# A change to a kernel

A Trainium2 kernel in Tile. Each change is traced through the code before it is run; then its result is given, and at the end why.

## The inputs

From the reference program:

~~~python
D_MODEL = 1024
BATCH = 1
SEQ = 1024
DEPTH = 1
DEC_BATCH = 8
DEC_SEQ = 1
PAST_LEN = 8192
PAGE_SIZE = 128
D_SSM = D_MODEL // 2
GROUP = 16
N_GROUPS = D_SSM // GROUP
P_STATE = 64
D_CONV = D_MODEL // 2
CONV_W = 31
D_FF = -(-8 * D_MODEL // (3 * 256)) * 256
D_IN = D_SSM + 2 * D_CONV + 2 * D_MODEL
DT_MIN = 1e-3
DT_MAX = 1e-1
EPS = 1e-6
kernel_name = "s5_conformer_gated_hybrid_step"
_first_inputs = setup_inputs
_narrow_inputs = setup_inputs
~~~

The reference program's inputs, by name, type and shape:

~~~text
x_prompt: float32 [1, 1024, 1024]
x_sample: float32 [8, 1, 1024]
state_ssm_re: float32 [1, 8, 32, 64]
state_ssm_im: float32 [1, 8, 32, 64]
state_conv: float32 [1, 8, 30, 512]
g_mix: float32 [1, 1024]
w_in: float32 [1, 1024, 3584]
ssm_a_re: float32 [1, 32, 64]
ssm_a_im: float32 [1, 32, 64]
ssm_log_dt: float32 [1, 32]
ssm_b_re: float32 [1, 32, 64, 16]
ssm_b_im: float32 [1, 32, 64, 16]
ssm_c_re: float32 [1, 32, 16, 64]
ssm_c_im: float32 [1, 32, 16, 64]
ssm_d: float32 [1, 512]
w_glu: float32 [1, 512, 2048]
conv_w: float32 [1, 31, 512]
conv_b: float32 [1, 512]
conv_ln_g: float32 [1, 512]
conv_ln_b: float32 [1, 512]
w_pw: float32 [1, 512, 1024]
w_out: float32 [1, 1024, 1024]
g_ffn: float32 [1, 1024]
w_ff_in: float32 [1, 1024, 5632]
w_ff_out: float32 [1, 2816, 1024]
g_final: float32 [1024]
~~~

## The kernel

This version passes the check below. Parts that the changes do not touch are left out, as marked.

~~~python
from contextlib import ExitStack
import concourse.bass as bass
import concourse.tile as tile
from concourse import bass_isa
from concourse import mybir
from concourse.masks import make_identity
from concourse._compat import with_exitstack
F32 = mybir.dt.float32
F32R = mybir.dt.float32r
BF16 = mybir.dt.bfloat16
F16 = mybir.dt.float16
I32 = mybir.dt.int32
AF = mybir.ActivationFunctionType
ALU = mybir.AluOpType
MUL, ADD, SUB, MAXI, MINI = ALU.mult, ALU.add, ALU.subtract, ALU.max, ALU.min
P = 128
D = 1024
G = 32
NS = 64
TOK = 1032
# ... lines 21 to 27 left out
RMAX = bass_isa.ReduceOp.max
# ... lines 29 to 31 left out
class S5:
    def __init__(self, tc, pool, ps, ins, zi):
        self.tc, self.nc, self.sp, self.ps, self.zi, self.ident = tc, tc.nc, pool, ps, zi, zi[:, :P]
        self.tp = self.bp = None
        self.E, self.M, self.Q, self.cosi, self.st, self.kv = {}, {}, {}, {}, {}, {}
        (self.sre, self.sim, self.a_re, self.a_im, self.log_dt, self.b_re, self.b_im,
         self.c_re, self.c_im, self.d) = ins
    def t(self, shape, name, tag=None, bufs=1, dt=F32):
        pool = {"~": self.tp, "^": self.kp}.get(name[0], self.sp if self.bp is None else self.bp)
        name = name.lstrip("~^")
        return pool.tile(shape, dt, name=name, tag=tag or name, bufs=bufs)
    def exp(self, out, x, n):
        V = self.nc.vector
        xc = self.t([P, n], "~ex_x", bufs=1)
# ... lines 46 to 60 left out
        V = self.nc.vector
# ... lines 62 to 81 left out
    def load_b(self, dma):
        self.cn = []
        for i, c in enumerate((self.c_re, self.c_im)):
            t = self.t([P, 4, 2, NS], "^cn", tag="W", bufs=2)
            src = c[0].rearrange("(q g) c p -> (g c) q p", q=4)
# ... lines 87 to 102 left out
    def prep_a(self):
        nc, V, A, T = self.nc, self.nc.vector, self.nc.scalar, self.nc.tensor
        ident = self.ident
        for m in range(4):
            self.nc.gpsimd.dma_start(self.kvd[m][:, :, 0:7].rearrange("c g l d -> (c g) (l d)"), self.zi[:, P:240])
        ps = self.ps.tile([P, 512], F32, name="pa", tag="ms")
# ... lines 109 to 112 left out
        are, aim = aa[:, 0], aa[:, 1]
# ... lines 114 to 142 left out
        cs = self.t([P, 2, n], "~cs")
# ... lines 144 to 156 left out
        pw = self.t([P, 2, 9, G], "~pw")
# ... lines 158 to 165 left out
        self.pw = pw
        self.are, self.aim, self.cs = are, aim, cs
    def prep_b(self):
        nc, V, A, T = self.nc, self.nc.vector, self.nc.scalar, self.nc.tensor
        are, aim, cs, pw = self.are, self.aim, self.cs, self.pw
# ... lines 171 to 214 left out
        for k in range(4):
# ... lines 216 to 222 left out
            lo, hi = slice(0, w), slice(w, 2 * w)
# ... lines 224 to 230 left out
    def prep_c(self):
        nc, V, A, T = self.nc, self.nc.vector, self.nc.scalar, self.nc.tensor
        ident = self.ident
# ... lines 234 to 256 left out
        V = self.nc.vector
# ... lines 258 to 268 left out
    def coef_w(self, m):
        nc, V, A, T = self.nc, self.nc.vector, self.nc.scalar, self.nc.tensor
        kv = self.t([P, 8, 16], "^kv", bufs=1)
        for h in range(2):
            b = 2 * m + h
            gs = slice(4 * b, 4 * b + 4)
# ... lines 275 to 291 left out
    def coef_m(self, m):
        SY = self.nc.sync
# ... lines 294 to 297 left out
        SY.dma_start(M, bass.AP(tensor=k.tensor, offset=k.offset, ap=[[16, 8], [1920, 16], [240, 8], [1, P]]))
    def coef_p(self, m):
        V, A, SY = self.nc.vector, self.nc.scalar, self.nc.sync
        pc = self.t([P, 3, 4, 8, 16], "^pc", bufs=1)
        sl = slice(4 * m, 4 * m + 4)
# ... lines 303 to 323 left out
    def s1(self, b, U):
        A, T = self.nc.scalar, self.nc.tensor
        E = self.E.pop(b)
        Xf = self.t([P, 4, 136], "X", tag="XY", bufs=6)
        Y = self.t([P, 4, 136], "Y", tag="XY", bufs=6)[:, :, :P]
        X = Xf[:, :, :P]
        self.st[b] = (X, Y, U, Xf)
# ... lines 331 to 339 left out
    def s2(self, b):
        V = self.nc.vector
        X, Y = self.st[b][:2]
# ... lines 343 to 350 left out
    def s3(self, b, gy_dma):
        nc, V, A, T = self.nc, self.nc.vector, self.nc.scalar, self.nc.tensor
        gs = slice(4 * b, 4 * b + 4)
        X, Y, U, Xf = self.st.pop(b)
# ... lines 355 to 364 left out
        gy = self.t([P, 4, 136], "gy", bufs=1)
        Qf = Q.rearrange("p g k c -> p g (k c)")
        for h in range(2):
            py = self.ps.tile([P, 512], F32, name="py", tag="ms")
            for g in range(2):
                o = py[:, g * 136:g * 136 + 136]
                T.matmul(o, Qf[:, 2 * h + g], H[:, 2 * h + g], start=True, stop=False)
                T.matmul(o, M[:, 4 * (b % 2) + 2 * h + g], U[:, 2 * h + g, 8:144], start=False, stop=True)
            A.copy(Xf[:, 2 * h:2 * h + 2].rearrange("p g n -> p (g n)"), py[:, :272])
        A.activation(gy, Xf, AF.Square)
        V.scalar_tensor_tensor(gy, gy, GELU_A / GELU_B, Xf, ADD, MUL)
        A.activation(gy, gy, AF.Sigmoid, scale=GELU_B)
        V.tensor_tensor(gy, gy, Xf, MUL)
        gy_dma(b, gy)
    def finish(self, rep, imp, res, ims):
        nc, V, A, T = self.nc, self.nc.vector, self.nc.scalar, self.nc.tensor
        ps = self.ps.tile([P, 512], F32, name="pf", tag="ms")
        T.transpose(ps[:G, :P], self.hf, self.ident)
        fo = self.t([G, P], "fo", tag="XY", bufs=6)
        A.copy(fo, ps[:G, :P])
# ... lines 385 to 388 left out
        V.tensor_tensor(hn, self.h0[:, 0], self.er.to_broadcast([P, 8, G]), MUL)
        V.tensor_tensor(h2, self.h0[:, 1], self.ei[:, 0:1].to_broadcast([P, 8, G]), MUL)
        V.tensor_tensor(hn, hn, h2, ADD)
        V.tensor_tensor(hn, hn, self.xs.rearrange("p g s -> p s g"), ADD)
        ps = self.ps.tile([P, 512], F32, name="pf2", tag="ms")
        hv = hn.rearrange("p s g -> p (s g)")
        for q_ in range(2):
            T.transpose(ps[:, q_ * P:(q_ + 1) * P], hv[:, q_ * P:(q_ + 1) * P], self.ident)
        so = self.t([P, 2, P], "so", tag="XY", bufs=6)
        A.copy(so.rearrange("p q n -> p (q n)"), ps[:, :256])
        nc.sync.dma_start(res[0].rearrange("(q s) g p -> (s g) q p", q=2), so[:, :, 0:64])
        nc.sync.dma_start(ims[0].rearrange("(q s) g p -> (s g) q p", q=2), so[:, :, 64:128])
EPS = 1e-6
CH = 344
DFF = 2816
# ... lines 404 to 407 left out
PW_ONE = 1065353216.0
@with_exitstack
def hybrid_step(ctx: ExitStack, tc: tile.TileContext, x_prompt, x_sample, state_ssm_re, state_ssm_im,
                state_conv, g_mix, w_in, ssm_a_re, ssm_a_im, ssm_log_dt, ssm_b_re, ssm_b_im,
                ssm_c_re, ssm_c_im, ssm_d, w_glu, conv_w, conv_b, conv_ln_g, conv_ln_b, w_pw, w_out,
                g_ffn, w_ff_in, w_ff_out, g_final,
                y_p, y_s, re_p, im_p, conv_p, re_s, im_s, conv_s):
    nc = tc.nc
    V, A, T, GP, SY = nc.vector, nc.scalar, nc.tensor, nc.gpsimd, nc.sync
    w_in, w_glu, w_pw, w_out = w_in[0], w_glu[0], w_pw[0], w_out[0]
    w_ff_in, w_ff_out = w_ff_in[0], w_ff_out[0]
    xk = x_prompt[0].rearrange("(j k) d -> k j d", k=8)
# ... lines 420 to 426 stand in the diff
    ud = [dp.tile([2, 8, 16, 8, P], F32, name=f"ud{i}") for i in range(2)]
    uds = [dp.tile([2, 16, 8, 8], F32, name=f"uds{i}") for i in range(2)]
    gd = dp.tile([512, 8, P], F32, name="gd")
    gds = dp.tile([512, 8], F32, name="gds")
    kvd = dp.tile([4, 16, 8, 15, 16], F32, name="kvd")
    uid = [0]
    def nm(s):
        uid[0] += 1
        return f"{s}_{uid[0]}"
    def sa(name, shape=(P, TOK), dt=F32):
        return pa.tile(list(shape), dt, name=nm(name), tag="a")
    def sb(name, shape=(P, TOK), dt=F32, tag="b"):
        return (pm if tag == "mg" else pb).tile(list(shape), dt, name=nm(name), tag=tag, bufs=NBT[tag])
    def hp():
        return tc.high_priority(offset=HPO)
    def c3(ap):
        return ap.rearrange("p (c n) -> p c n", c=3)
    def wdma(src, r0, kt, c0):
        with hp():
            raw = wp.tile([P, kt, P], F32, name=nm("wr"), tag="wr")
            SY.dma_start(raw, src[r0:r0 + kt * P, c0:c0 + P].rearrange("(t p) m -> p t m", p=P))
        return raw
    def wsplit(raw, hi, lo, parts=1):
        with hp():
            A.copy(hi, raw)
            n = raw.shape[1] // parts
            for i in range(parts):
                sl = slice(i * n, (i + 1) * n)
# ... lines 455 to 479 stand in the diff
            n = raw.shape[1] // parts
            for i in range(parts):
                sl = slice(i * n, (i + 1) * n)
                V.scalar_tensor_tensor(lo[:, sl], raw[:, sl], s, hi[:, sl], MUL, SUB)
# ... lines 484 to 499 stand in the diff
        hi, lo = w
        n = len(acts)
        for k in range(n):
            ah, al = acts[k]
            for i, (ww, aa) in enumerate(((hi, ah), (hi, al), (lo, ah))):
# ... lines 505 to 530 stand in the diff
        t = cp.tile([P, 9], F32, name=nm("rt"), tag="rt", bufs=2)[:r, :n]
        V.tensor_scalar(v[:, 0], ss, 64 * scale, 64 * EPS, MUL, ADD)
        V.tensor_scalar(y, v[:, 0].bitcast(I32), -0.5, -550020641.0, MUL, ADD)
        V.tensor_scalar(v[:, 1], ss, 16 * scale, 16 * EPS, MUL, ADD)
        V.tensor_scalar(v[:, 2], ss, 4 * scale, 4 * EPS, MUL, ADD)
        f = y.bitcast(F32)
        for i in range(3):
            if n == 1:
                V.scalar_tensor_tensor(t, f, f, v[:, i], MUL, MUL)
            else:
                V.tensor_tensor(t, f, f, MUL)
                V.tensor_tensor(t, t, v[:, i], MUL)
            V.scalar_tensor_tensor(f, t, -3.0, f, ADD, MUL)
        return f
    zi = cp.tile([P, 240], F32, name="zi")
    ident = zi[:, :P]
    make_identity(nc, ident)
    GP.memset(zi[:, P:], 0.0)
    ones = cp.tile([P, P], F32, name="ones")
    GP.memset(ones, 1.0)
    e5, e5c, e5t, est = ExitStack(), ExitStack(), ExitStack(), ExitStack()
    sp = e5.enter_context(tc.tile_pool(name="s5p", bufs=1, side="right"))
    kp = e5c.enter_context(tc.tile_pool(name="s5c", bufs=1))
    tp = e5t.enter_context(tc.tile_pool(name="s5t", bufs=1))
    px = est.enter_context(tc.tile_pool(name="px", bufs=1))
    pst = est.enter_context(tc.tile_pool(name="pst", bufs=3, space=bass.MemoryType.PSUM))
    groups = ((0, 1), (2, 3), (4, 5), (6, 7, 8))
    xt = [None] * 9
    xn = []
    for _ in range(8):
        t = sa("xn", (P, 2, TOK), F16)
        xn.append((t[:, 0], t[:, 1]))
    def load_x(k):
        xt[k] = sa("xt", (P, D))
        if k < 8:
            SY.dma_start(xt[k], xk[k])
        else:
            SY.dma_start(xt[k][0:8], xsm)
    s5 = S5(tc, sp, ms, (state_ssm_re, state_ssm_im, ssm_a_re, ssm_a_im, ssm_log_dt, ssm_b_re, ssm_b_im,
                         ssm_c_re, ssm_c_im, ssm_d), zi)
    s5.tp, s5.kp, s5.kvd = tp, kp, kvd
    gv = cp.tile([8, P], F32, name="gv")
    A.dma_start(gv, g_mix[0].rearrange("(r p) -> r p", p=P))
    gw = tp.tile([20, P], F32, name="gw")
    with hp():
        load_x(0)
        load_x(1)
    s5.load_a(GP)
    with hp():
        load_x(2)
    raw = [wdma(w_in, 0, 8, P * m) for m in range(2)]
# ... lines 582 to 586 left out
    for r0, src, n in ((0, g_ffn, 8), (8, conv_b, 4), (12, conv_ln_g, 4), (16, conv_ln_b, 4)):
        GP.dma_start(gw[r0:r0 + n], src[0].rearrange("(r p) -> r p", p=P))
    pt = ms.tile([P, 512], F32, name="pgv", tag="ms")
    T.transpose(pt[:, :8], gv, ident[:8, :8])
    gt = cp.tile([P, 28], F32, name="gt")
    V.tensor_copy(gt[:, 0:8], pt[:, :8])
    gmx, gff, cbt, lng, lnb = (gt[:, a:b] for a, b in ((0, 8), (8, 16), (16, 20), (20, 24), (24, 28)))
    gxc = cp.tile([P, 2], F32, name="gxc")
# ... lines 595 to 598 left out
    pt = ms.tile([P, 512], F32, name="pgm", tag="ms")
    T.matmul(pt[:, 0:1], ones[:8, :], gmt[:, 1:2], start=True, stop=True)
    pow2(pt[:, 0:1], gxc[:, 0:1])
    V.tensor_scalar(gt[:, 0:8], gt[:, 0:8], gxc[:, 0:1], None, MUL)
    V.tensor_scalar(gxc[:, 1:2], gxc[:, 0:1].bitcast(I32), -1.0, 3 * PW_ONE, MUL, ADD)
    s5.prep(0)
    def norm(ks):
        n = len(ks)
        with hp():
            ss = cp.tile([P, 3], F32, name=nm("ss"), tag="ss", bufs=2)
            if 8 in ks:
                GP.memset(ss, 1.0)
            junk = px.tile([P, D], BF16, name=nm("junk"), tag="junk", bufs=1)
            for i, k in enumerate(ks):
                r = P if k < 8 else 8
                A.activation(junk[:r], xt[k][:r], AF.Square, accum_out=ss[:r, i:i + 1])
            for i, k in enumerate(ks):
                r = P if k < 8 else 8
                f = rsqrt(ss[:, i:i + 1], 1, 1.0 / D)
                if k < 2:
                    V.tensor_scalar(xt[k], xt[k], f, None, MUL)
                else:
                    A.mul(xt[k][:r], xt[k][:r], f[:r])
    def cols(gr):
        return gr[0] * P, sum(P if k < 8 else 8 for k in gr)
    def xpose(gr):
        c0, w = cols(gr)
        with hp():
            for kt in range(8):
                pt = pst.tile([P, 512], F32, name=nm("ptr"), tag="pt")
                for i, k in enumerate(gr):
                    r = P if k < 8 else 8
                    T.transpose(pt[:, i * P:i * P + r], xt[k][:r, kt * P:(kt + 1) * P], ident[:r, :r])
                h, l = xn[kt]
                split(pt[:, :w], h[:, c0:c0 + w], l[:, c0:c0 + w], gmx[:, kt:kt + 1])
    def u_mm(gr, m, o):
        c0, w = cols(gr)
        hi, lo = wu[m]
        for k in range(8):
            ah, al = xn[k]
            for i, (ww, aa) in enumerate(((hi, ah), (hi, al), (lo, ah))):
                T.matmul(o, ww[:, k], aa[:, c0:c0 + w], start=(k == 0 and i == 0), stop=(k == 7 and i == 2))
    def u_chunk(c, h):
        gr = groups[c]
        c0, w = cols(gr)
        n = 1 if c == 3 else 2
        ut = px.tile([P, 2, 264], F32, name=nm("ut"), tag="ut", bufs=2)
        for i in range(0, 2, n):
            pt = pst.tile([P, 512], F32, name=nm("pu"), tag="pu")
# ... lines 648 to 654 stand in the diff
                dst = ud[h][i, 7 - k] if k < 8 else uds[h][i]
                SY.dma_start(dst.rearrange("c g j -> g c j"), src)
    def wpair():
        return [wp.tile([P, 8, P], F16, name=nm(t), tag=t) for t in ("wh", "wl")]
    def kt_(tag, n=8, bufs=1):
        return kp.tile([P, n, P], F16, name=nm("wu"), tag=tag, bufs=bufs)
    norm((0,))
# ... lines 662 to 679 stand in the diff
    for c in range(1, 4):
        if c < 3:
            norm(groups[c + 1])
        u_chunk(c, 0)
        if c < 3:
            xpose(groups[c + 1])
        if c == 1:
            s5.prep(2)
# ... lines 688 to 693 stand in the diff
            cw = cp.tile([P, 4, CW], F32, name="cw")
            A.copy(cw.rearrange("p m i -> p (m i)"), pg[:, :4 * CW])
            cws = cp.tile([P, 4, 16], F32, name="cws")
            A.copy(cws[:, :, 0:1], cw[:, :, 0:1])
            V.tensor_tensor(cws[:, :, 1:16], cw[:, :, 2:CW:2], cw[:, :, 1:CW:2], ADD)
        if c == 3:
            s5.coef_w(0)
            s5.coef_m(0)
# ... lines 702 to 705 left out
    emm = ctx.enter_context(ExitStack())
    mm = emm.enter_context(tc.tile_pool(name="mm", bufs=2, space=bass.MemoryType.PSUM))
    bp = ctx.enter_context(ExitStack())
    s5.bp = bp.enter_context(tc.tile_pool(name="s5d", bufs=1, side="right", reuse_waits="tile"))
    def gy_dma(b, gy):
        for g in range(4):
            r0 = 64 * b + 16 * g
            SY.dma_start(gd[r0:r0 + 16].rearrange("c k j -> k c j"), gy[:, g, 0:128])
        SY.dma_start(gds[64 * b:64 * b + 64].rearrange("(g c) s -> c g s", g=4), gy[0:16, :, 128:136])
    def load_u(b):
        m, g = b // 2, slice(4 * (b % 2), 4 * (b % 2) + 4)
        U = s5.bp.tile([P, 4, 144], F32, name=nm("U"), tag="U", bufs=4)
        GP.memset(U[:, :, 0:8], 0.0)
        GP.memset(U[:, :, 136:144], 0.0)
        with hp():
            SY.dma_start(U[:, :, 8:136], ud[m // 2][m % 2].rearrange("k c g j -> (k c) g j")[:, g])
            SY.dma_start(U[0:16, :, 0:8], uds[m // 2][m % 2][:, g])
            SY.dma_start(U[112:128, :, 136:144], uds[m // 2][m % 2][:, g])
        return U
    for t in range(10):
        if t < 8:
            s5.s1(t, load_u(t))
# ... lines 728 to 735 left out
        if 1 <= t < 9:
            s5.coef_q(t - 1)
        if t % 2 == 0 and 2 <= t < 8:
            s5.coef_p(t // 2)
    e5c.close()
    pm = ctx.enter_context(tc.tile_pool(name="pm", bufs=NBT["mg"], reuse_waits="tile"))
    s5.finish(re_p, im_p, re_s, im_s)
    bp.close()
# ... lines 744 to 754 stand in the diff
            for b in range(3):
                k = 2 if b == 2 else 3
                V.scalar_tensor_tensor(cv[:, 3 * b:3 * b + k], z[:, b, :k * P].rearrange("p (k j) -> p k j", k=k), inv,
                                       sg[:, 3 * b * P:(3 * b + k) * P].rearrange("p (k j) -> p k j", k=k), MUL, MUL)
            V.scalar_tensor_tensor(c[:, D:], z[:, 2, 2 * P:2 * P + 8], inv, sg[:, D:], MUL, MUL)
        t = cp.tile([P, 40], F32, name=nm("tq"), tag="tq", bufs=4)
        A.copy(t, c[:, D - 32:])
        cc.append(c)
        tq.append(t)
    def conv(m):
        c = cc[m]
        a = sa("acc")
        xe, xo = (c[:, :D].rearrange("p (i h) -> p h i", h=2)[:, h] for h in range(2))
        ye, yo = a[:, 0:HT], a[:, HT:D]
        t2 = cp.tile([P, HT + 1], F32, name=nm("t2"), tag="t2")
        tb = t2 if m == 0 else pb.tile([P, HT + 1], F32, name=nm("tb"), tag="tb")
        GP.memset(tb[:, 0:1], 0.0)
        tv = t2[:, 1:]
        def fir(o, x, w):
            n = len(w)
            A.mul(o, x, w[0])
# ... lines 776 to 780 left out
        V.scalar_tensor_tensor(yo, yo, cbt[:, m:m + 1], ye, ADD, SUB)
        fir(tb[:, 1:], xo, [cw[:, m, q:q + 1] for q in range(29, -1, -2)])
        V.tensor_tensor(yo, yo, tb[:, 1:], SUB)
        V.scalar_tensor_tensor(ye, ye, cbt[:, m:m + 1], tb[:, 0:HT], ADD, ADD)
        acc.append(a)
    def sample_out(m):
        V.tensor_scalar(acc[m][:, D:], rds[m], cbt[:, m:m + 1], None, ADD)
# ... lines 788 to 792 left out
    pb = ctx.enter_context(tc.tile_pool(name="pb", bufs=1, reuse_waits="tile"))
    rds = []
    def sconv(m):
        pt = ms.tile([P, 512], F32, name=nm("psc"), tag="ms")
        for q in range(2):
            T.transpose(pt[:, q * 120:(q + 1) * 120], scn[:, q, m * P:(m + 1) * P], ident[:120, :120])
        pr = cp.tile([P, 8, CW - 1], F32, name=nm("pr"), tag="pr", bufs=1)
        rd = cp.tile([P, 8], F32, name=nm("rd"), tag="rd", bufs=4)
        V.tensor_tensor(pr, pt[:, :240].rearrange("p (s i) -> p s i", s=8),
                        cw[:, m:m + 1, 0:CW - 1].to_broadcast([P, 8, CW - 1]), MUL)
# ... lines 803 to 838 stand in the diff
        if m + GA < 8:
            gate_a(m + GA)
        glu(m)
        if m == 0:
            for i in range(4):
                sconv(i)
    sample_out(0)
    for m in range(1, 4):
        conv(m)
        sample_out(m)
        if m == 1:
            s = sa("lns")
            V.tensor_tensor(s, acc[0], acc[1], ADD)
        else:
            V.tensor_tensor(s, s, acc[m], ADD)
    ncv = ms.tile([P, 512], F32, name="ncv", tag="ms")
    for m in range(4):
        T.transpose(ncv[:40, m * P:(m + 1) * P], tq[m], ident)
    nco = sb("nco", (40, 512))
# ... lines 858 to 886 stand in the diff
        with hp():
            T.matmul(pt[:, :CH], ones, s[:, c * CH:(c + 1) * CH], start=True, stop=True)
            A.mul(mu[:, c * CH:(c + 1) * CH], pt[:, :CH], 1.0 / 512)
    sq = sb("lnq", tag="gy")
    tmp = (s, sb("lnt", tag="gy"))
    for m in range(4):
        V.tensor_tensor(acc[m], acc[m], mu, SUB)
        if m == 0:
            A.activation(sq, acc[m], AF.Square)
# ... lines 896 to 902 stand in the diff
        sg = sb("csg", tag="gy")
        A.activation(sg, a, AF.Sigmoid, bias=lnb[:, m:m + 1])
        o = sa("cs")
        ov = o[:, :D].rearrange("p (k h j) -> p h k j", h=2, j=P)
        av, gv_ = (v[:, :D].rearrange("p (h j k) -> p h k j", h=2, j=P) for v in (a, sg))
        for h in range(2):
            V.scalar_tensor_tensor(ov[:, h], av[:, h], lnb[:, m:m + 1], gv_[:, h], ADD, MUL)
        V.scalar_tensor_tensor(o[:, D:], a[:, D:], lnb[:, m:m + 1], sg[:, D:], ADD, MUL)
# ... lines 911 to 951 stand in the diff
                for i in range(4):
                    T.transpose(pt[:, i * P:(i + 1) * P], xc[:, 4 * q + i], ident)
                A.copy(xT[:, 512 * q:512 * q + 512], pt)
# ... lines 955 to 988 stand in the diff
    wl = []
    def wlast(i):
        with hp():
# ... lines 992 to 1015 stand in the diff
    tr = ctx.enter_context(tc.tile_pool(name="tr", bufs=3, space=bass.MemoryType.PSUM))
    for gr in ((5, 6, 7, 8), (0, 1, 2), (3, 4)):
        c0, w = cols(gr)
        for m in range(8):
            pt = ms.tile([P, 512], F32, name=nm("pfo"), tag="ms")
            for k in range(nb):
                for i, (a, b) in enumerate(((0, 0), (0, 1), (1, 0))):
# ... lines 1023 to 1029 stand in the diff
            for m in range(8):
                T.transpose(pt[:r, m // 4, (m % 4) * P:(m % 4 + 1) * P], x1[m][:, k * P:k * P + r], ident)
            yo = sb("yo", (P, D))
            ss = cp.tile([P, 1], F32, name=nm("ss"), tag="ss", bufs=2)
            A.activation(yo[:r].rearrange("p (a b) -> p a b", a=2), pt[:r, 0:2], AF.Square,
                         accum_out=ss[:r, 0:1])
            f = rsqrt(ss[:r, 0:1], 1, 1.0 / D, r)
            dst = yk[k] if k < 8 else ysm
            step = 1 if k in (3, 4) else 2
            for h in range(0, 2, step):
                c = slice(512 * h, 512 * (h + step))
                V.scalar_tensor_tensor(yo[:r, c].rearrange("p (a b) -> p a b", a=step), pt[:r, h:h + step], f[:r, 0:1],
                                       gf[:r, c].rearrange("p (a b) -> p a b", a=step), MUL, MUL)
                SY.dma_start(dst[:, c], yo[:r, c])
NA = 21
# ... lines 1045 to 1051 stand in the diff
_INS = ['x_prompt', 'x_sample', 'state_ssm_re', 'state_ssm_im', 'state_conv', 'g_mix', 'w_in', 'ssm_a_re',
        'ssm_a_im', 'ssm_log_dt', 'ssm_b_re', 'ssm_b_im', 'ssm_c_re', 'ssm_c_im', 'ssm_d', 'w_glu', 'conv_w',
        'conv_b', 'conv_ln_g', 'conv_ln_b', 'w_pw', 'w_out', 'g_ffn', 'w_ff_in', 'w_ff_out', 'g_final']
_OUTS = [(1, 1024, 1024), (8, 1, 1024), (1, 1, 32, 64), (1, 1, 32, 64), (1, 1, 30, 512),
         (1, 8, 32, 64), (1, 8, 32, 64), (1, 8, 30, 512)]
def kernel(**inputs):
    import numpy as _np
    import concourse.bacc as _bacc
    from concourse.bass_utils import run_bass_kernel_spmd as _run
    nc = _bacc.Bacc("TRN2", target_bir_lowering=False, num_devices=1)
    arrays, args = {}, []
    for name in _INS:
        a = _np.ascontiguousarray(inputs[name])
        arrays[f"in_{name}_dram"] = a
        args.append(nc.dram_tensor(f"in_{name}_dram", a.shape, mybir.dt.from_np(a.dtype), kind="ExternalInput").ap())
    for i, shape in enumerate(_OUTS):
        args.append(nc.dram_tensor(f"out_{i}_dram", shape, F32, kind="ExternalOutput").ap())
# ... lines 1069 to 1072 left out
~~~

## The check

Each version is built for the chip and then run in the instruction-level simulator with its race detector on. The run must end, and the outputs must be finite and agree with the reference within bounds. A version can fail by a data race, a semaphore race, a deadlock, NaN or inf, wrong values, a read of memory that it has not written, or a refusal by the build. The simulator fills memory that was never written with NaN and refuses most reads of bytes that still belong to an earlier tile. Tile gives a tile its slot at its first write; tiles of one tag take their slots in the order in which the code first writes them, while other ready work may be reordered; a deadlock over slots is found when the kernel is built. The race detector takes semaphore waits and drains, with what follows from them, as order. Queue order serves between TensorE's matmuls and transposes, except in the row-tile case below; on another engine it does not order a compute instruction's write after an earlier compute instruction's read, whatever the distance. It also counts as data races, when nothing orders them, two engines on one PSUM bank and 32-partition quadrant, reads included; two matmuls from different row tiles of one tiling mode into one bank and quadrant; and two Pool instructions in which different Q7 cores both read or both write the same 16 partitions, the cores being counted from each operand's start partition. A wait on an engine's compute instruction covers its earlier compute instructions. Most reads of SBUF or PSUM bytes last written under another tensor's name are refused, padding included.

## Change 1, to the kernel above

~~~diff
--- before.py
+++ after.py
@@ -420,7 +420,7 @@
     yk = y_p[0].rearrange("(j k) d -> k j d", k=8)
     xsm, ysm = x_sample[:, 0, :], y_s[:, 0, :]
     cp = ctx.enter_context(tc.tile_pool(name="cp", bufs=1))
-    wp = ctx.enter_context(tc.tile_pool(name="wp", bufs=2))
+    wp = ctx.enter_context(tc.tile_pool(name="wp", bufs=3))
     pa = ctx.enter_context(tc.tile_pool(name="pa", bufs=NA))
     ms = ctx.enter_context(tc.tile_pool(name="ms", bufs=2, space=bass.MemoryType.PSUM))
     dp = ctx.enter_context(tc.tile_pool(name="dp", bufs=1, space=bass.MemoryType.DRAM))
@@ -455,25 +455,47 @@
                 V.tensor_tensor(lo[:, sl], raw[:, sl], hi[:, sl].bitcast(F32), SUB)
         return hi, lo
     def pow2(v, o):
-        y = cp.tile([P, 1], I32, name=nm("py"), tag="py", bufs=4)
+        n = v.shape[1]
+        y = cp.tile([P, 8], I32, name=nm("py"), tag="py", bufs=4)[:, :n]
         V.tensor_scalar(y, v.bitcast(I32), -0.5, PW_C, MUL, ADD)
         V.tensor_scalar(o.bitcast(I32), y, PW_MASK, None, ALU.bitwise_and)
         return o
-    def wscale(raws, his):
+    def rest(s, o):
+        V.tensor_scalar(o, s.bitcast(I32), -1.0, 3 * PW_ONE, MUL, ADD)
+        return o
+    def invs(s, cx, tag="inv", bufs=6):
+        n = s.shape[1]
+        o = cp.tile([P, n], F32, name=nm("inv"), tag=tag, bufs=bufs)
+        V.tensor_scalar(o.bitcast(I32), s.bitcast(I32), -1.0, cx, MUL, ADD)
+        return o
+    def sumsq(src, junk, o):
+        with nc.allow_low_precision(reason="bound of a scale"):
+            A.activation(junk, src, AF.Square, accum_out=o)
+    def spread(ss, tag):
+        n = ss.shape[1]
+        v = cp.tile([P, 8], F32, name=nm("sv"), tag=tag, bufs=4)[:, :n]
+        GP.partition_all_reduce(v, ss, P, RMAX)
+        if n > 1:
+            t = cp.tile([P, 1], F32, name=nm("sm"), tag=tag + "m", bufs=4)
+            V.tensor_reduce(t, v, mybir.AxisListType.X, MAXI)
+            v = t
+        V.tensor_scalar(v, v, 1e-28, None, MAXI)
+        return v
+    def wscale(raws, his, o=None):
         with tc.high_priority(offset=HPS):
             ss = cp.tile([P, 2], F32, name=nm("wss"), tag="wss", bufs=4)
             for i, raw in enumerate(raws):
-                with nc.allow_low_precision(reason="bound of a scale"):
-                    A.activation(his[i].bitcast(BF16), raw, AF.Square, accum_out=ss[:, i:i + 1])
-            v = cp.tile([P, 2], F32, name=nm("wsv"), tag="wsv", bufs=4)
-            n = len(raws)
-            GP.partition_all_reduce(v[:, :n], ss[:, :n], P, RMAX)
-            if n == 2:
-                V.tensor_tensor(v[:, 0:1], v[:, 0:1], v[:, 1:2], MAXI)
-            sc = cp.tile([P, 2], F32, name=nm("wsc"), tag="wsc", bufs=6)
-            pow2(v[:, 0:1], sc[:, 0:1])
-            V.tensor_scalar(sc[:, 1:2].bitcast(I32), sc[:, 0:1].bitcast(I32), -1.0, gxc[:, 1:2], MUL, ADD)
-        return sc[:, 0:1], sc[:, 1:2]
+                sumsq(raw, his[i].bitcast(BF16), ss[:, i:i + 1])
+            v = spread(ss[:, :len(raws)], "wsv")
+            if o is None:
+                o = cp.tile([P, 1], F32, name=nm("wsc"), tag="wsc", bufs=6)
+            pow2(v, o)
+        return o
+    def ascale(ss, tag):
+        o = cp.tile([P, 2], F32, name=nm("asc"), tag=tag, bufs=2)
+        pow2(spread(ss, "asv"), o[:, 0:1])
+        rest(o[:, 0:1], o[:, 1:2])
+        return o[:, 0:1], o[:, 1:2]
     def wsplit16(raw, hi, lo, s, parts=1):
         with hp():
             A.mul(hi, raw, s)
@@ -484,16 +506,18 @@
         return hi, lo
     def wload(src, r0, kt, c0):
         raw = wdma(src, r0, kt, c0)
-        return wsplit(raw, wp.tile([P, kt, P], F32R, name=nm("wh"), tag="wh"),
-                      wp.tile([P, kt, P], F32R, name=nm("wl"), tag="wl"))
-    def wload2(src, cs):
+        hi, lo = (wp.tile([P, kt, P], F16, name=nm(t), tag=t) for t in ("wh", "wl"))
+        s = wscale([raw], [hi])
+        return wsplit16(raw, hi, lo, s), s
+    def wload2(src, cs, dst=None, o=None):
         with hp():
             raw = wp.tile([P, 2, 4, P], F32, name=nm("wr"), tag="wr")
             for i, c0 in enumerate(cs):
                 SY.dma_start(raw[:, i], src[:, c0:c0 + P].rearrange("(t p) m -> p t m", p=P))
-        h, l = wsplit(raw, wp.tile([P, 2, 4, P], F32R, name=nm("wh"), tag="wh"),
-                      wp.tile([P, 2, 4, P], F32R, name=nm("wl"), tag="wl"))
-        return [(h[:, i], l[:, i]) for i in range(2)]
+        h, l = dst or (wp.tile([P, 2, 4, P], F16, name=nm(t), tag=t) for t in ("wh", "wl"))
+        s = wscale([raw], [h], o)
+        wsplit16(raw, h, l, s)
+        return [(h[:, i], l[:, i]) for i in range(2)], s
     def mpsum():
         return mm.tile([P, 3, 512], F32, name=nm("mm"), tag="mm")
     def mtile(w, acts, pt, bounds):
@@ -505,26 +529,17 @@
                 for c, (a, b) in enumerate(zip(bounds, bounds[1:])):
                     T.matmul(pt[:, c, :b - a], ww[:, k], aa[:, a:b],
                              start=(k == 0 and i == 0), stop=(k == n - 1 and i == 2))
-    def lin(src, c0, acts, r0=0, bounds=(0, CH, 2 * CH, TOK), w=None):
-        w = w or wload(src, r0, len(acts), c0)
-        pt = mpsum()
-        mtile(w, acts, pt, bounds)
-        return pt[:, :, :bounds[1]]
-    def lin16(src, c0, acts, bounds=(0, CH, 2 * CH, TOK)):
-        raw = wdma(src, 0, len(acts), c0)
-        hi, lo = (wp.tile([P, 8, P], F16, name=nm(t), tag=t) for t in ("wh", "wl"))
-        s, inv = wscale([raw], [hi])
-        w = wsplit16(raw, hi, lo, s)
+    def lin(src, c0, acts, cx, r0=0, bounds=(0, CH, 2 * CH, TOK), w=None):
+        w, s = w or wload(src, r0, len(acts), c0)
+        inv = invs(s, cx)
         pt = mpsum()
         mtile(w, acts, pt, bounds)
         return pt[:, :, :bounds[1]], inv
-    def split(src, hi, lo, g=None):
-        if g is None:
-            A.copy(hi, src)
-            V.tensor_tensor(lo, src, hi.bitcast(F32), SUB)
-        else:
-            A.mul(hi, src, g)
-            V.scalar_tensor_tensor(lo, src, g, hi.bitcast(F32) if hi.dtype == F32R else hi, MUL, SUB)
+    def pair(t):
+        return t[:, 0], t[:, 1]
+    def split(src, hi, lo, g):
+        A.mul(hi, src, g)
+        V.scalar_tensor_tensor(lo, src, g, hi, MUL, SUB)
     def rsqrt(ss, n, scale, r=P):
         v = cp.tile([P, 3, 9], F32, name=nm("rv"), tag="rv", bufs=2)[:r, :, :n]
         y = cp.tile([P, 9], I32, name=nm("ry"), tag="ry", bufs=3)[:r, :n]
@@ -648,7 +663,7 @@
             for q in range(n):
                 u_mm(gr, 2 * h + i + q, pt[:, q * w:q * w + w])
             with hp():
-                A.mul(ut[:, i:i + n, :w], pt[:, :n * w].rearrange("p (a n) -> p a n", a=n), wus[h][1])
+                A.mul(ut[:, i:i + n, :w], pt[:, :n * w].rearrange("p (a n) -> p a n", a=n), wui[h])
         for i in range(2):
             for k in gr:
                 src = ut[:, i, k * P - c0:k * P - c0 + (P if k < 8 else 8)]
@@ -662,18 +677,20 @@
     norm((1,))
     pairs = [wpair(), wpair()]
     wus = [wscale(raw, [p[0] for p in pairs])]
-    wu = [wsplit16(raw[0], *pairs[0], wus[0][0], parts=4)]
+    wui = [invs(wus[0], gxc[:, 1:2], "uinv", 2)]
+    wu = [wsplit16(raw[0], *pairs[0], wus[0], parts=4)]
     xpose(groups[0])
-    wu.append(wsplit16(raw[1], *pairs[1], wus[0][0], parts=4))
+    wu.append(wsplit16(raw[1], *pairs[1], wus[0], parts=4))
     raw += [wdma(w_in, 0, 8, P * m) for m in range(2, 4)]
     for k in range(NX, 9):
         load_x(k)
     norm(groups[1])
     pairs = [[kt_(t, bufs=2) for _ in range(2)] for t in ("cosi", "M")]
     wus.append(wscale(raw[2:4], [p[0] for p in pairs]))
-    wu.append(wsplit16(raw[2], *pairs[0], wus[1][0]))
+    wui.append(invs(wus[1], gxc[:, 1:2], "uinv", 2))
+    wu.append(wsplit16(raw[2], *pairs[0], wus[1]))
     u_chunk(0, 0)
-    wu.append(wsplit16(raw[3], *pairs[1], wus[1][0]))
+    wu.append(wsplit16(raw[3], *pairs[1], wus[1]))
     xpose(groups[1])
     s5.prep(1)
     u_chunk(0, 1)
@@ -688,6 +705,20 @@
             pg = ms.tile([P, 512], F32, name="pgw", tag="ms")
             T.transpose(pg[:, :20], gw, ident[:20, :20])
             V.tensor_copy(gt[:, 8:28], pg[:, :20])
+            gb3 = cp.tile([P, 3], F32, name="gb3")
+            for i, (a, b) in enumerate(((8, 16), (20, 24), (24, 28))):
+                V.tensor_reduce(gb3[:, i:i + 1], gt[:, a:b], mybir.AxisListType.X, MAXI, apply_absolute_value=True)
+            gb4 = cp.tile([P, 3], F32, name="gb4")
+            GP.partition_all_reduce(gb4, gb3, P, RMAX)
+            gbv = cp.tile([P, 2], F32, name="gbv")
+            V.tensor_scalar(gbv[:, 0:1], gb4[:, 0:1], 32.0, None, MUL)
+            V.scalar_tensor_tensor(gbv[:, 1:2], gb4[:, 1:2], 22.75, gb4[:, 2:3], MUL, ADD)
+            V.tensor_tensor(gbv, gbv, gbv, MUL)
+            V.tensor_scalar(gbv, gbv, 1e-28, None, MAXI)
+            gsc = cp.tile([P, 4], F32, name="gsc")
+            pow2(gbv, gsc[:, 0:2])
+            rest(gsc[:, 0:2], gsc[:, 2:4])
+            V.tensor_scalar(gff, gff, gsc[:, 0:1], None, MUL)
             pg = ms.tile([P, 512], F32, name="pcw", tag="ms")
             for m in range(4):
                 T.transpose(pg[:, m * CW:(m + 1) * CW], cwn[:, m * P:(m + 1) * P], ident[:CW, :CW])
@@ -744,11 +775,11 @@
     e5.close()
     cc, acc, tq = [], [], []
     def conv_in(m):
-        z, inv = lin16(w_in, 1024 + m * P, xn)
+        z, inv = lin(w_in, 1024 + m * P, xn, gxc[:, 1:2])
         sg = sa("sg")
         with hp():
             A.activation(c3(sg), z, AF.Sigmoid, scale=inv)
-        z, inv = lin16(w_in, 512 + m * P, xn, bounds=(0, 3 * P, 6 * P, TOK))
+        z, inv = lin(w_in, 512 + m * P, xn, gxc[:, 1:2], bounds=(0, 3 * P, 6 * P, TOK))
         c = sa("c")
         with hp():
             cv = c[:, :D].rearrange("p (j k) -> p k j", k=8)
@@ -803,36 +834,40 @@
         V.tensor_reduce(rd, pr, mybir.AxisListType.X, ADD)
         V.scalar_tensor_tensor(rd, tq[m][:, 32:40], cw[:, m, CW - 1:CW], rd, MUL, ADD)
         rds.append(rd)
-    gy = []
+    gy, gyt = [], []
+    gss = cp.tile([P, 4], F32, name="gss")
     for m in range(4):
         t = sb("gyt")
         SY.dma_start(t[:, :D], gd[m * P:(m + 1) * P].rearrange("r k j -> r (k j)"))
         SY.dma_start(t[:, D:], gds[m * P:(m + 1) * P])
-        h, l = sb("gyh", dt=F32R, tag="gy"), sb("gyl", dt=F32R, tag="gy")
-        split(t, h, l)
-        gy.append((h, l))
+        gyt.append(t)
+        gy.append(pair(sb("gyp", (P, 2, TOK), F16, tag="gy")))
+        sumsq(t, gy[m][1].bitcast(BF16), gss[:, m:m + 1])
+    gys, gyc = ascale(gss, "gysc")
+    for m in range(4):
+        split(gyt[m], *gy[m], gys)
     scn = sb("scn", (120, 2, 512))
     A.dma_start(scn, state_conv[0].rearrange("(q s) i c -> (s i) q c", q=2))
     for q in range(4):
         A.dma_start(conv_s[0].rearrange("(a s) i c -> s i a c", a=2)[q, 0:CW - 2], scn[q * 30 + 1:q * 30 + 30])
     mg = []
     def gate_a(m):
-        z, inv = lin16(w_in, 1536 + m * P, xn)
+        z, inv = lin(w_in, 1536 + m * P, xn, gxc[:, 1:2])
         t = sb("mg", tag="mg")
         with hp():
             A.activation(c3(t), z, AF.Sigmoid, scale=inv)
         mg.append(t)
     def glu(m):
         t = mg[m]
-        w = wload2(w_glu, (D + m * P, m * P))
-        z = lin(w_glu, D + m * P, gy, w=w[0])
+        w, ws = wload2(w_glu, (D + m * P, m * P))
+        z, inv = lin(w_glu, 0, gy, gyc, w=(w[0], ws))
         sg = sb("ysg")
         with hp():
-            A.activation(c3(sg), z, AF.Sigmoid)
+            A.activation(c3(sg), z, AF.Sigmoid, scale=inv)
             V.tensor_tensor(t, t, sg, MUL)
-        z = lin(w_glu, m * P, gy, w=w[1])
-        with hp():
-            V.tensor_tensor(c3(t), z, c3(t), MUL)
+        z, inv = lin(w_glu, 0, gy, gyc, w=(w[1], ws))
+        with hp():
+            V.scalar_tensor_tensor(c3(t), z, inv, c3(t), MUL, MUL)
     for m in range(GA):
         gate_a(m)
     for m in range(8):
@@ -858,29 +893,43 @@
     A.copy(nco, ncv[:40])
     SY.dma_start(conv_p[0, 0], nco[2:32])
     SY.dma_start(conv_s[0][:, CW - 2], nco[32:40])
-    def stat_rstd(ssq, scale, rb, tag):
+    def stat_rstd(ssq, scale, ks, put):
+        n = len(ks)
         pt = ms.tile([P, 512], F32, name=nm("pst"), tag="ms")
-        for k in range(9):
+        st = cp.tile([P, 9], F32, name=nm("st"), tag="st", bufs=2)
+        full = sum(k < 8 for k in ks)
+        o = 0
+        for i, k in enumerate(ks):
             r = P if k < 8 else 8
-            T.matmul(pt[:r, k:k + 1], ssq[:, k * P:k * P + r], ones[:, 0:1], start=True, stop=True)
-        st = cp.tile([P, 9], F32, name=nm("st"), tag="st", bufs=2)
-        GP.memset(st[:, 8:9], 1.0)
-        V.tensor_copy(st[:, 0:8], pt[:, 0:8])
-        V.tensor_copy(st[0:8, 8:9], pt[0:8, 8:9])
-        f = rsqrt(st, 9, scale)
-        dg = sb("dg", tag=tag)
-        dv = dg[:, :D].rearrange("p (k j) -> p k j", k=8)
-        for k in range(0, 8, 4):
-            V.tensor_tensor(dv[:, k:k + 4], ident[:, None, :].to_broadcast([P, 4, P]),
-                            f[:, k:k + 4][:, :, None].to_broadcast([P, 4, P]), MUL)
-        V.tensor_scalar(dg[0:8, D:], ident[0:8, 0:8], f[0:8, 8:9], None, MUL)
-        for q in range(3):
+            T.matmul(pt[:r, i:i + 1], ssq[:, o:o + r], ones[:, 0:1], start=True, stop=True)
+            o += r
+        if full < n:
+            GP.memset(st[:, full:n], 1.0)
+            V.tensor_copy(st[0:8, full:n], pt[0:8, full:n])
+        V.tensor_copy(st[:, 0:full], pt[:, 0:full])
+        f = rsqrt(st[:, :n], n, scale)
+        for i in range(0, full, 4):
+            w = min(4, full - i)
+            dg = sb("dg", (P, 4, P), tag="t")
+            V.tensor_tensor(dg[:, :w], ident[:, None, :].to_broadcast([P, w, P]),
+                            f[:, i:i + w][:, :, None].to_broadcast([P, w, P]), MUL)
             pt = ms.tile([P, 512], F32, name=nm("prb"), tag="ms")
-            r, w = (P, 512) if q < 2 else (8, 8)
             with hp():
-                T.matmul(pt[:, :w], ones[:r, :], dg[:r, 512 * q:512 * q + w], start=True, stop=True)
-                A.copy(rb[:, 512 * q:512 * q + w], pt[:, :w])
-        return rb
+                T.matmul(pt[:, :w * P], ones, dg[:, :w].rearrange("p k j -> p (k j)"), start=True, stop=True)
+                if i + w == full and full < n and w < 4:
+                    d8 = cp.tile([8, 8], F32, name=nm("d8"), tag="d8", bufs=2)
+                    V.tensor_scalar(d8, ident[0:8, 0:8], f[0:8, full:n], None, MUL)
+                    T.matmul(pt[:, w * P:w * P + 8], ones[:8, :], d8, start=True, stop=True)
+                    put(i * P, pt[:, :w * P + 8])
+                    return
+                put(i * P, pt[:, :w * P])
+        if full < n:
+            d8 = cp.tile([8, 8], F32, name=nm("d8"), tag="d8", bufs=2)
+            V.tensor_scalar(d8, ident[0:8, 0:8], f[0:8, full:n], None, MUL)
+            pt = ms.tile([P, 512], F32, name=nm("prb"), tag="ms")
+            with hp():
+                T.matmul(pt[:, :8], ones[:8, :], d8, start=True, stop=True)
+                put(full * P, pt[:, :8])
     mu = sa("mu")
     for c in range(3):
         pt = ms.tile([P, 512], F32, name=nm("pmu"), tag="ms")
@@ -896,7 +945,8 @@
         else:
             A.activation(tmp[m % 2], acc[m], AF.Square)
             V.tensor_tensor(sq, sq, tmp[m % 2], ADD)
-    rb = stat_rstd(sq, 1.0 / 512, sb("rb"), "gy")
+    rb = sb("rb")
+    stat_rstd(sq, 1.0 / 512, range(9), lambda o, p: A.copy(rb[:, o:o + p.shape[1]], p))
     for m in range(4):
         a = acc[m]
         V.scalar_tensor_tensor(a, a, lng[:, m:m + 1], rb, MUL, MUL)
@@ -911,41 +961,17 @@
         acc[m] = o
     gb = {}
     def gate_b(m):
-        z, inv = lin16(w_in, 2560 + m * P, xn)
+        z, inv = lin(w_in, 2560 + m * P, xn, gxc[:, 1:2])
         gb[m] = sb("gb")
         with hp():
             A.activation(c3(gb[m]), z, AF.Sigmoid, scale=inv)
-    mh, wpw = [], []
-    def pw(m):
-        if m % 2 == 0:
-            wpw[:] = wload2(w_pw, (m * P, m * P + P))
-        z = lin(w_pw, m * P, ch, w=wpw[m % 2])
-        with hp():
-            V.tensor_tensor(c3(gb[m]), z, c3(gb[m]), MUL)
-        V.tensor_tensor(mg[m], mg[m], gb[m], ADD)
-        h, l = sa("mh", dt=F32R), sa("ml", dt=F32R)
-        split(mg[m], h, l)
-        mh.append((h, l))
-    for m in range(GB):
-        gate_b(m)
-    ch = []
-    for m in range(4):
-        h, l = sb("cah", dt=F32R, tag="gy"), sb("cal", dt=F32R, tag="gy")
-        split(acc[m], h, l)
-        ch.append((h, l))
-    for m in range(8):
-        if m + GB < 8:
-            gate_b(m + GB)
-        pw(m)
-    x1, xg = [], []
-    sq = sb("ssq")
-    for m in range(8):
-        with hp():
-            xc = wp.tile([P, 8, P], F32, name=nm("xc"), tag="wr")
-            SY.dma_start(xc, x_prompt[0][:, m * P:(m + 1) * P].rearrange("(j k) d -> j k d", k=8))
+    x1 = [None] * 8
+    def residual(m):
+        xc = sb("xc", (P, 8, P))
+        SY.dma_start(xc, x_prompt[0][:, m * P:(m + 1) * P].rearrange("(j k) d -> j k d", k=8))
         xcs = cp.tile([8, P], F32, name=nm("xcs"), tag="xcs", bufs=2)
         SY.dma_start(xcs, xsm[:, m * P:(m + 1) * P])
-        xT = sb("xT")
+        x1[m] = xT = sa("x1")
         for q in range(3):
             pt = ms.tile([P, 512], F32, name=nm("pxt"), tag="ms")
             if q < 2:
@@ -955,34 +981,120 @@
             else:
                 T.transpose(pt[:, :8], xcs, ident[:8, :8])
                 A.copy(xT[:, D:], pt[:, :8])
-        z = lin(w_out, m * P, mh)
-        x = sb("x1", tag="mg")
-        with hp():
-            V.tensor_tensor(c3(x), z, c3(xT), ADD)
-        x1.append(x)
-        if m == 0:
-            A.activation(sq, x, AF.Square)
+    wpw, mss = [], cp.tile([P, 8], F32, name="mss")
+    def pw(m):
+        if m % 2 == 0:
+            wpw[:] = wload2(w_pw, (m * P, m * P + P))
+        z, inv = lin(w_pw, 0, ch, gsc[:, 3:4], w=(wpw[0][m % 2], wpw[1]))
+        with hp():
+            V.scalar_tensor_tensor(c3(gb[m]), z, inv, c3(gb[m]), MUL, MUL)
+            V.tensor_tensor(mg[m], mg[m], gb[m], ADD)
+            sumsq(mg[m], gb[m].bitcast(BF16)[:, :TOK], mss[:, m:m + 1])
+    for m in range(GB):
+        gate_b(m)
+    ch = []
+    for m in range(4):
+        h, l = pair(sb("chp", (P, 2, TOK), F16, tag="gy"))
+        split(acc[m], h, l, gsc[:, 1:2])
+        ch.append((h, l))
+    for m in range(8):
+        if m + GB < 8:
+            gate_b(m + GB)
+        pw(m)
+    B3 = (0, 3 * P, 6 * P, TOK)
+    K3 = ((0, 1, 2), (3, 4, 5), (6, 7, 8))
+    G3 = ((0, 1, 2), (3, 4, 5), (6, 7))
+    def mcol(w, acts, o):
+        n = len(acts)
+        for k in range(n):
+            for i, (a, b) in enumerate(((0, 0), (0, 1), (1, 0))):
+                T.matmul(o, w[a][:, k], acts[k][b], start=(k == 0 and i == 0), stop=(k == n - 1 and i == 2))
+    mh = [pair(sa("mh", (P, 2, TOK), F16) if m < 5 else sb("mh", (P, 2, TOK), F16, tag="gy")) for m in range(8)]
+    with hp():
+        msc, mcx = ascale(mss, "msc")
+        for c in range(3):
+            for m in range(8):
+                sl = slice(B3[c], B3[c + 1])
+                split(mg[m][:, sl], mh[m][0][:, sl], mh[m][1][:, sl], msc)
+    wo, so = [], cp.tile([P, 8], F32, name="so")
+    def wout(m):
+        raw = wdma(w_out, 0, 8, m * P)
+        t = pair(sa("wo", (P, 2, 8, P), F16))
+        s = wscale([raw], [t[0]], so[:, m:m + 1])
+        wo.append(wsplit16(raw, t[0], t[1], s))
+    xg = []
+    def out(c):
+        a, b = B3[c], B3[c + 1]
+        w = b - a
+        inv = io
+        sq = sb("sq", (P, 384), tag="t")
+        for gr in G3:
+            pt = mpsum()
+            for i, m in enumerate(gr):
+                mcol(wo[m], [(h[:, a:b], l[:, a:b]) for h, l in mh], pt[:, i, :w])
+                x = x1[m][:, a:b]
+                with hp():
+                    V.scalar_tensor_tensor(x, pt[:, i, :w], inv[:, m:m + 1], x, MUL, ADD)
+                    if m == 0:
+                        A.activation(sq[:, :w], x, AF.Square)
+                    else:
+                        t = sb("sqt", (P, 384), tag="t")
+                        A.activation(t[:, :w], x, AF.Square)
+                        V.tensor_tensor(sq[:, :w], sq[:, :w], t[:, :w], ADD)
+        if c == 0:
+            xg.extend(pair(sb("xgp", (P, 2, TOK), F16, tag="mg")) for _ in range(8))
+        def put(o, p):
+            for m in range(8):
+                t = sb("xgt", (P, 384), tag="t")
+                V.scalar_tensor_tensor(t[:, :w], x1[m][:, a:b], gff[:, m:m + 1], p, MUL, MUL)
+                h, l = xg[m]
+                A.copy(h[:, a:b], t[:, :w])
+                V.tensor_tensor(l[:, a:b], t[:, :w], h[:, a:b], SUB)
+        with hp():
+            stat_rstd(sq, 1.0 / D, K3[c], put)
+    for m in range(8):
+        residual(m)
+        wout(m)
+    io = invs(so, mcx, "io", 1)
+    for c in range(3):
+        out(c)
+    def ff_in(n, ss):
+        if n == 0:
+            ws = [wload(w_ff_in, 0, 8, c0) for c0 in (0, DFF)]
+            inv = [invs(s, gsc[:, 2:3]) for _, s in ws]
+            pts = [mpsum() for _ in range(2)]
+            for cs in ((0, 1), (2,)):
+                for q in range(2):
+                    for c in cs:
+                        a, b = B3[c], B3[c + 1]
+                        mcol(ws[q][0], [(h[:, a:b], l[:, a:b]) for h, l in xg], pts[q][:, c, :b - a])
+            g1, s1 = sa("g1"), sb("s1")
+            with hp():
+                for d, z, (a, b) in ((0, slice(0, 2), (0, 768)), (1, 2, (768, TOK))):
+                    v = [t[:, a:b] if d else t[:, a:b].rearrange("p (c n) -> p c n", c=2) for t in (s1, g1)]
+                    n_ = (b - a) if d else 384
+                    A.activation(v[0], pts[0][:, z, :n_], AF.Sigmoid, scale=inv[0])
+                    V.scalar_tensor_tensor(v[1], pts[0][:, z, :n_], inv[0], v[0], MUL, MUL)
+                    V.scalar_tensor_tensor(v[1], pts[1][:, z, :n_], inv[1], v[1], MUL, MUL)
         else:
-            A.activation(xT, x, AF.Square)
-            V.tensor_tensor(sq, sq, xT, ADD)
-        h, l = sb("xgh", dt=F32R, tag="gy"), sa("xgl", dt=F32R)
-        split(x, h, l, gff[:, m:m + 1])
-        xg.append((h, l))
-    rb = stat_rstd(sq, 1.0 / D, sb("rb"), "b")
-    def ff_in(n):
-        z = lin(w_ff_in, n * P, xg)
-        g1, s1 = sb("g1"), sb("s1")
-        with hp():
-            V.tensor_tensor(c3(g1), z, c3(rb), MUL)
-        A.activation(s1, g1, AF.Sigmoid)
-        V.tensor_tensor(g1, g1, s1, MUL)
-        z = lin(w_ff_in, DFF + n * P, xg)
-        with hp():
-            V.tensor_tensor(c3(s1), z, c3(rb), MUL)
-        V.tensor_tensor(g1, g1, s1, MUL)
-        h, l = sa("fh", dt=F32R), sa("fl", dt=F32R)
-        split(g1, h, l)
-        return h, l
+            z, inv = lin(w_ff_in, n * P, xg, gsc[:, 2:3])
+            g1, s1 = sa("g1"), sb("s1")
+            with hp():
+                A.activation(c3(s1), z, AF.Sigmoid, scale=inv)
+                V.scalar_tensor_tensor(c3(g1), z, inv, c3(s1), MUL, MUL)
+            z, inv = lin(w_ff_in, DFF + n * P, xg, gsc[:, 2:3])
+            with hp():
+                V.scalar_tensor_tensor(c3(g1), z, inv, c3(g1), MUL, MUL)
+        sumsq(g1, s1.bitcast(BF16)[:, :TOK], ss)
+        return g1
+    def hsplit(gs, ss):
+        s, cx = ascale(ss, "hsc")
+        out = []
+        for g1 in gs:
+            h, l = pair(sa("hp", (P, 2, TOK), F16))
+            split(g1, h, l, s)
+            out.append((h, l))
+        return out, cx
     blocks = FBLK
     starts = [sum(blocks[:i]) for i in range(len(blocks))]
     nb = blocks[-1]
@@ -992,24 +1104,36 @@
             raw = wp.tile([P, nb, 2 * P], F32, name=nm("wr"), tag="wr")
             SY.dma_start(raw, w_ff_out[starts[-1] * P:, 2 * i * P:2 * (i + 1) * P]
                          .rearrange("(t p) m -> p t m", p=P))
-        h, l = wsplit(raw, sa("wlh", (P, nb, 2 * P), F32R), sa("wll", (P, nb, 2 * P), F32R))
+        h, l = pair(sa("wlp", (P, 2, nb, 2 * P), F16))
+        s = wscale([raw], [h], swl[:, i:i + 1])
+        wsplit16(raw, h, l, s)
         wl.extend((h[:, :, j * P:(j + 1) * P], l[:, :, j * P:(j + 1) * P]) for j in range(2))
-    hid = [ff_in(n) for n in range(blocks[0])]
-    for b in range(len(blocks)):
-        nxt = []
-        last = b == len(blocks) - 1
-        if not last:
-            nxt.append(ff_in(starts[b + 1]))
-            if b == len(blocks) - 2:
-                nxt += [ff_in(starts[b + 1] + i) for i in range(1, blocks[b + 1])]
-            for m in range(8):
-                if b == len(blocks) - 2 and m >= 4:
-                    wlast(m - 4)
-                z = lin(w_ff_out, m * P, hid, r0=starts[b] * P)
-                with hp():
-                    V.tensor_tensor(c3(x1[m]), z, c3(x1[m]), ADD)
-            nxt += [ff_in(starts[b + 1] + i) for i in range(len(nxt), blocks[b + 1])]
-            hid = nxt
+    swl = cp.tile([P, 4], F32, name="swl")
+    def block(b):
+        ss = cp.tile([P, 8], F32, name=nm("hss"), tag="hss", bufs=2)[:, :blocks[b]]
+        return ss, []
+    def fill(b, blk, n):
+        ss, gs = blk
+        for i in range(len(gs), min(n, blocks[b])):
+            gs.append(ff_in(starts[b] + i, ss[:, i:i + 1]))
+        return blk
+    cur = fill(0, block(0), 9)
+    for b in range(len(blocks) - 1):
+        hid, cx = hsplit(cur[1], cur[0])
+        nxt = fill(b + 1, block(b + 1), 1 if b < len(blocks) - 2 else 9)
+        if b == len(blocks) - 2:
+            lhid = hsplit(nxt[1], nxt[0])
+        for m in range(8):
+            if b == len(blocks) - 2 and m >= 4:
+                wlast(m - 4)
+            z, inv = lin(w_ff_out, m * P, hid, cx, r0=starts[b] * P)
+            with hp():
+                V.scalar_tensor_tensor(c3(x1[m]), z, inv, c3(x1[m]), MUL, ADD)
+        if b == len(blocks) - 2:
+            hid, cx = lhid
+        else:
+            cur = fill(b + 1, nxt, 9)
+    iwl = invs(swl, cx, "iwl", 1)
     gf = sb("gf", (P, D), tag="gy")
     SY.dma_start(gf, g_final[None, :].to_broadcast([P, D]))
     emm.close()
@@ -1023,7 +1147,8 @@
                     T.matmul(pt[:, :w], wl[m][a][:, k], hid[k][b][:, c0:c0 + w],
                              start=(k == 0 and i == 0), stop=(k == nb - 1 and i == 2))
             with hp():
-                V.tensor_tensor(x1[m][:, c0:c0 + w], pt[:, :w], x1[m][:, c0:c0 + w], ADD)
+                V.scalar_tensor_tensor(x1[m][:, c0:c0 + w], pt[:, :w], iwl[:, m // 2:m // 2 + 1], x1[m][:, c0:c0 + w],
+                                       MUL, ADD)
         for k in gr:
             r = P if k < 8 else 8
             pt = tr.tile([P, 2, 512], F32, name=nm("tr"), tag="tr")
@@ -1045,7 +1170,7 @@
 NX = 5
 GA = 3
 GB = 3
-NBT = {"gy": 8, "mg": 8, "b": 5}
+NBT = {"gy": 4, "mg": 8, "b": 5, "t": 6}
 HPO = 3000
 HPS = 20000
 FBLK = [5, 5, 5, 4, 3]
~~~

### Trace

1. Hunks in the diff's order.
- `wp` goes from bufs 2 to 3.
- `pow2` takes n columns. `rest`, `invs`, `sumsq`, `spread`, `ascale` are new, and `wscale` returns only the scale.
- `wload` and `wload2` make F16 pairs. `lin` absorbs `lin16` and returns `inv`.
- `u_chunk` reads `wui[h]` (tag "uinv").
- `gb3`, `gb4`, `gbv`, `gsc` are new, and `gff` is scaled in place.
- `gy` becomes four F16 pairs in tag "gy".
- `stat_rstd` works in pieces through `put`, with `dg` in tag "t" and `d8` in `cp`.
- `residual`, `wout`, `out(c)` replace the output loop. `mh[0..4]`, `wo`, `x1` use tag "a", mh[5..7] use "gy" and `xg` uses "mg".
- `ff_in`, `hsplit`, `wlast`, `block`, `fill` carry scales. The last product uses `iwl`.
- `NBT` becomes gy 4, t 6.

2. Does `wp` grow? Before: wr, wh and wl at 4096 B, two each, 24576 B. After: wr 3 x 4096 = 12288, wh and wl 3 x 2048 = 6144 each, 24576 B in all. No growth. In `pb`, gy loses 4 x 4128 = 16512 B and t adds 6 x 2048 = 12288 B. `cp` gains only some dozens of tiny tiles. Its total cannot be formed from the printed lines.

3. Is the exponent arithmetic right? Let one = `PW_ONE`. A power-of-two scale has bits one + k. `rest` writes the number 3·one − (one + ka), and `invs` subtracts one + kw, leaving one − ka − kw, the bits of 1/(sa·sw). All terms are multiples of 2^23 below 2^32, exact in the fp32 ALU. `cx` is a [P,1] fp32 pointer beside an immediate, as `gxc[:, 1:2]` was.

4. Who writes each scale before it is read? `gsc[:, 0:2]` comes from `pow2(gbv, ...)` with n = 2, and `rest` fills 2:4. `gff` is 8:16, `lng` 20:24 and `lnb` 24:28, matching `gb3` columns 0, 1, 2. An RMS-normalised value is at most sqrt(1024) = 32 and a LayerNorm one at most sqrt(512) = 22.63, below 22.75. The bounds hold, and SiLU does not enlarge magnitude. `ch` uses `gsc[:, 1:2]` with inverse 3:4, and `xg` uses column 0 (through `gff`) with inverse 2:3. The indices agree.

5. Is the junk from `sumsq` ever taken for data? For `gy` it goes to the lo half, which `split` later overwrites through V. In `pw` it goes to `gb[m]` after the product and addition have read it. In `ff_in` it goes to `s1` after its last read. In `wscale` it goes to hi, then `A.mul(hi, raw, s)` rewrites it. Tile orders these accesses.

6. Does `spread` read anything unwritten? `gss` has four columns and all four are filled before `ascale`. `mss` has eight, filled by pw(0) to pw(7). `hss` is cut to `blocks[b]`, and `fill(..., 9)` completes it before `hsplit`. At b = 3, `nxt` is filled to 3 before `lhid`. `swl` columns 0 to 3 are written by wlast(0..3) at m = 4..7, before `iwl`. `so` gets 0..7 in `wout`, before `io`.

7. `stat_rstd`, `range(9)`: full = 8, n = 9. i = 0 and 4 have w = 4, so the inner return is not taken; `put(0)`, `put(512)`, then `d8` and `put(1024, 8)`. This covers 1032 columns. For K3[0], full = n = 3, w = 3, one put of 384. For K3[2], full = 2, n = 3, w = 2: the diagonal fills 0:256, `d8` fills 256:264, and `put` receives 264 columns; `out(2)` has w = 1032 − 768 = 264. Shapes agree. The second matmul's start clears the bank's bits but not the data; the Trainium skill (PSUM) says only bits are cleared. Neither group accumulates later, so nothing is lost. Rows 8 and up of the last `st` column are 1.0 from the memset.

8. Can tag "a" run out at 21 slots? Live together in `out`: `mh` 5, `x1` 8, `wo` 8 = 21, exactly `NA`. Are earlier tiles gone? `xn` last serves gate_b(7), the convolution outputs serve the `ch` splits, and both precede the `mh` splits, which need all of `mss`. `mu` and `lns` are finished too. wo[7] therefore gets the last slot. The next request, `g1` of ff_in(0), follows out(2), whose matmuls free `mh` and `wo`. No circle.

9. Later in "a": at b = 3 there are 8 `x1`, 4 `hid` pairs, 3 `g1` and 3 `lhid` pairs, 18. After the splits `g1` goes, and four `wlp` make 19. A block of five needs 8 + 5 + 5 = 18 in its split. `wlp` is 2·3·256·2 = 3072 B and `wo` 4096 B, both under 4128.

10. Tag "gy" with 4: gyp x4, lnq, lnt, csg x4, chp x4, mh[5..7], gf. `lnq` waits for glu(7), which needs nothing from `lnq`. mh[5] waits for chp, free after pw(7), itself before `msc`. Tag "mg": `xg` takes its slots after the splits of all three column ranges have read `mg`. Tag "b": four `gyt` plus `scn` is five; the first `ysg` takes a `gyt` slot after `split`. `gb` peaks at four.

11. Tag "t": `sq` is held while `sqt`, one or two at a time, passes; then `dg`, then eight `xgt`, each freed by its copy and subtraction. The `p` bank in `ms` is held meanwhile, but `xgt` needs no PSUM slot. The next `sq` follows the last `xgt`. It drains.

12. PSUM: `mm` has 2 x 3 banks and `ms` 2, eight. ff_in(0) opens both `mm` tiles once `out(2)` has released its own. `pts[q][:, 0:2, :384]` and `[:, 2, :264]` are written in full before A and V read them. Every V product has at most one PSUM input, within the Trainium skill's VectorE limit (PSUM). GpSimd sees only SBUF.

13. Small-tile rings: "hsc" bufs 2 covers the current `cx` and `lhid`'s. "inv" 6 has at most a few open. "uinv" 2 holds both `wui`. In "wh", `wpw` and a gate coexist in three slots. `wui[1]` is made before u_chunk(0, 1). The final product uses column m // 2, matching `wlast(i)`'s two blocks.

14. Operand forms: `wsplit16` on [P,2,4,128] is contiguous on all operands; `gb[m].bitcast(BF16)[:, :TOK]` stays inside 2064 elements. `PW_C` is in a left-out line, so the F16 headroom constant is not visible.

15. Forecast: no fault follows from the printed lines. The riskiest new access is the wo[7] write with tag "a" full at 21, closed by `xn`, `acc` and the conv tiles being released before the `mh` splits. Remaining doubt lies in the small growth of `cp` and builder forms.

Verdict before the run: it passes the check (chance of passing: 77 in 100).

### Result

The version passed the check.

## Why change 1 passed

A near version deadlocked:

~~~text
DeadlockException: Deadlock detected!
Tile wlh_1564_13238 (needed by I-13241, InstActivation from kernel.py::473) is waiting for a slot of tag 'a' of pool 'pa' (bufs=21); all of that tag's slots are held by hp_1410_12219, hp_1411_12222, hp_1412_12225, hp_1413_12228, hp_1479_12800, hp_1480_12803, hp_1481_12806, wlh_1519_13031, wlh_1534_13100, wlh_1549_13169, wll_1520_13032, wll_1535_13101, wll_1550_13170, x1_605_5929, x1_616_5962, x1_627_5995, x1_638_6028, x1_649_6061, x1_660_6094, x1_671_6127, x1_682_6160.
[cut]
~~~

From that version to this one:

~~~diff
--- before.py
+++ after.py
@@ -1105,5 +1105,5 @@
             SY.dma_start(raw, w_ff_out[starts[-1] * P:, 2 * i * P:2 * (i + 1) * P]
                          .rearrange("(t p) m -> p t m", p=P))
-        h, l = (sa(t, (P, nb, 2 * P), F16) for t in ("wlh", "wll"))
+        h, l = pair(sa("wlp", (P, 2, nb, 2 * P), F16))
         s = wscale([raw], [h], swl[:, i:i + 1])
         wsplit16(raw, h, l, s)
~~~

The place that decides between the two versions is tag "a" of `pa` at `blocks[b]` = 4, followed by 3, where `wlast(3)` runs at m = 7. The live tiles are 8 `x1`, 4 `hid` pairs, 3 `lhid` pairs and the weights of four `wlast` calls. `h, l = pair(sa("wlp", (P, 2, nb, 2 * P), F16))` spends one slot per call: 8 + 4 + 3 + 4 = 19 of 21.

The near version took two slots per call, `wlh` and `wll`: 8 + 4 + 3 + 8 = 23. Its message lists 8 `x1`, 7 `hp`, 3 `wlh` and 3 `wll`, which is 21, with the fourth `wlh` waiting. None of these can leave. `lhid`, the `wl` tiles and `x1` serve the last product, and the four older `hp` tiles must still feed the product of m = 7, which comes after `wlast(3)`.

That product is likely held back through tag "wss". The blocked activation is also the first write of its `ss`, and the `ss` of m = 7 must be written after it. The message does not name this second link.

The deciding rule comes from the message and Tile's slot order: a tile needs a free slot at its first write. The build stopped there, so no program existed.

On a chip. No chip run of this version is shown, and a pass in the simulator leaves that open.

The trace in hindsight. The forecast was right. Step 9 decided it: it counted 8 + 4 + 3 + 4 = 19 with "four `wlp`", and the near version's 23 confirms the method. It did not say why the four `hid` pairs stay live through `wlast(3)`; the product of m = 7 comes later in the code. Step 8's 8 + 8 + 5 = 21 for `out` also recounts, and the build accepted it. Step 15 ranked `wo[7]` as riskiest; the run shows a full tag that drains there. The result settles the `cp` space, which step 2 could not total, and the builder forms. Step 14 left the headroom of `PW_C` to a left-out line; the simulator's values agree for the check's inputs only.

To carry over. When a change keeps weight tiles resident in a tag shared with activations, count slots at the last such load, including operands that a later product still reads. Count hi and lo as two slots unless they share one tile.
